# A change to a kernel

A Trainium2 kernel in raw Bass. Each change is traced through the code before it is run; then its result is given, and at the end why.

## The inputs

From the reference program:

~~~python
D_MODEL = 1024
BATCH = 1
SEQ = 512
DEPTH = 4
CHUNK = 64
N_MIXERS = 3
EPS = 1e-6
N_FOX = (DEPTH + 2) // 3
N_S5 = (DEPTH + 1) // 3
N_POOL = DEPTH // 3
FOX_HEADS = 16
FOX_HEAD_DIM = D_MODEL // FOX_HEADS
Q_BLOCK = 128
FOX_IN = 3 * D_MODEL + FOX_HEADS
FORGET_BIAS_CENTER = 3.0
S5_GROUP = 16
S5_GROUPS = D_MODEL // S5_GROUP
S5_STATE = 64
S5_DT_MIN = 1e-3
S5_DT_MAX = 1e-1
POOL_WINDOWS = (2, 4, 8, 16)
POOL_GROUPS = len(POOL_WINDOWS)
POOL_WIDTH = D_MODEL // POOL_GROUPS
D_FF = -(-8 * D_MODEL // (3 * 256)) * 256
F32 = jnp.float32
DEPTH_2 = 2
MLA_HEADS = 8
QK_NOPE_DIM = 64
QK_ROPE_DIM = 32
V_HEAD_DIM = 64
Q_LORA_RANK = 256
KV_LORA_RANK = 128
QK_HEAD_DIM = QK_NOPE_DIM + QK_ROPE_DIM
D_ATTN = MLA_HEADS * V_HEAD_DIM
ROPE_THETA = 10000.0
SSD_HEADS = 8
SSD_HEAD_DIM = 64
SSD_GROUPS = 2
SSD_STATE = 128
CONV_WIDTH = 4
CHUNK_2 = 128
D_SSD = SSD_HEADS * SSD_HEAD_DIM
D_CONV = D_SSD + 2 * SSD_GROUPS * SSD_STATE
D_MIX = D_ATTN + D_SSD
N_MOD = 6
def setup_inputs(seed=0):
    out = dict(first_inputs(seed))
    for name, value in second_inputs(seed + 1).items():
        if name != "x":
            out[name + "_2"] = value
    return out
def setup_inputs(seed=0):
    import zlib
    import numpy as np
    out = dict(_drawn_inputs(seed))
    spreads = {}
    factors = {'s5_a_re': 8.0,
     'pool_b': 8.0,
     'norm2_w_2': 2.722,
     'b_ada_2': 3.353,
     'q_a_norm_w_2': 8.0,
     'kv_a_norm_w_2': 8.0,
     'q_nope_norm_w_2': 8.0,
     'q_pe_norm_w_2': 8.0,
     'k_nope_norm_w_2': 8.0,
     'k_pe_norm_w_2': 8.0,
     'conv_b_2': 8.0,
     'd_skip_2': 3.04,
     'ssd_norm_w_2': 3.938}
    for name, (base, spread) in spreads.items():
        noise = np.random.default_rng([zlib.crc32(name.encode()), seed]).standard_normal(out[name].shape)
        drawn = base * np.exp(spread * noise) if base else spread * noise
        out[name] = __import__('jax').numpy.asarray(drawn.astype(out[name].dtype))
    for name, factor in factors.items():
        out[name] = (out[name] * factor).astype(out[name].dtype)
    return out
~~~

## The kernel

This version passes the check below. Parts that the changes do not touch are left out, as marked.

~~~python
import itertools
from contextlib import ExitStack, contextmanager
import numpy as np
import concourse.bass as bass
from concourse import mybir
F32 = mybir.dt.float32
F32R = mybir.dt.float32r
BF16 = mybir.dt.bfloat16
I32 = mybir.dt.int32
ALU = mybir.AluOpType
ACT = mybir.ActivationFunctionType
AX = mybir.AxisListType
P = 128
S = 512
ST = S // P
# ... lines 16 to 41 left out
        self.sem = sem
        self.done = 0
    def at(self, n):
        return n + self.done
SEMAPHORES = """
# ... lines 47 to 52 left out
    cb_ready acsT_ready xdtd_ready bt_ready2 st_ready am_ready decay_ready xdt_ready l_ready sc_ready
# ... lines 54 to 63 left out
        self.sem, self.base, self.k = sem, 0, 0
# ... lines 65 to 77 left out
    at, n = {}, 0
    for name, rows in (("mix", 32), ("ffn", 32), ("final", 8), ("s5_d", 8), ("pool_b", 8), ("pool_s", 8)):
        at[name] = n
# ... lines 81 to 83 left out
        at[name] = n
# ... lines 85 to 87 left out
        at[name] = n
# ... lines 89 to 114 left out
    at, n = {}, 0
    for k, v in parts.items():
        at[k] = (n, n + v.shape[1])
        n += v.shape[1]
    return at, np.concatenate(list(parts.values()), axis=1).astype(np.float32)
# ... lines 120 to 126 left out
class Machine:
# ... lines 128 to 135 left out
        def at(name, floats, shape, dt=F32):
            return nc.alloc_sbuf_tensor_at(name, shape, dt, offset=base + 4 * floats)
# ... lines 138 to 178 left out
        self.both = sb("both", [P, 4 * ST])
# ... lines 180 to 193 left out
        self.ps = ctx.enter_context(nc.psum_tensor("ps", [P, 8, S], F32))
# ... lines 195 to 197 left out
        self.sem = {name: c.sem for name, c in self.counts.items()}
# ... lines 199 to 211 left out
    def at(self, name, n):
        return n + self.counts[name].done
# ... lines 214 to 227 left out
    def keep_warm(self, bank, n):
        for _ in range(n):
            self.nc.tensor.matmul(self.ps[:, bank, :], self.identb[:], self.pastb[:].rearrange("p (a n) -> p a n", a=1).broadcast_to([P, ST, P]), start=True, stop=True)
# ... lines 231 to 297 left out
class Stats:
    def __init__(self, m, known=False):
        self.m, self.known = m, known
    def tensor(self, e):
# ... lines 302 to 305 left out
        if not self.known:
            last.then_inc(m.sem["sums_done"], 1)
            m.keep_warm(6, 3)
# ... lines 309 to 312 left out
        m.keep_warm(7, 15)
# ... lines 314 to 582 left out
        at = lambda tile, n, off=0: flat[:, tile * S + off:tile * S + off + n]
# ... lines 584 to 630 left out
        tr, mm, ps, ident = nc.tensor.transpose, nc.tensor.matmul, m.ps, m.c("ident")
# ... lines 632 to 724 left out
        act, ps = nc.scalar.activation, m.ps
# ... lines 726 to 792 left out
        sm, ps = self.sm, m.ps
# ... lines 794 to 964 left out
    before = after = None
# ... lines 966 to 1287 left out
class SplitDown(Split):
# ... lines 1289 to 1298 left out
    def tensor(self, e):
# ... lines 1300 to 1313 left out
        if self.last:
            m.keep_warm(6, 12)
# ... lines 1316 to 1474 left out
        out, at = m.ps[:, 2 + t % 2, 0:n], slice(t * P, n)
# ... lines 1476 to 1675 left out
        bank = m.ps[:, 2 + t % 2, :]
        mm(bank[:, 0:n], self.up.q(m, s)[:, t * P:n], self.up.k(m, s)[:, 0:n], start=True, stop=False)
        mm(bank[:, t * P:n], m.identb[:], m.futureb[:], start=False, stop=True).then_inc(m.sem["logits_ready"], 1)
class SplitProject(Split):
# ... lines 1680 to 1687 left out
    def tensor(self, e):
# ... lines 1689 to 1700 left out
        m.keep_warm(6, 20)
# ... lines 1702 to 1956 left out
        at = 0 if j == 0 else D_XBC + 256 * (j - 2) if j < 6 else D_ZI + 256 * (j - 6)
# ... lines 1958 to 2044 left out
            e.wait_ge(m.sem["rms_spread"], m.at("rms_spread", 2))
            for k in range(DK):
                last = stt(m.x[:, k, :], m.x[:, k, :], m.col("final", k), m.ps[:, 5, :], ALU.mult, ALU.mult)
            last.then_inc(m.sem["x_scaled"], 1)
            e.wait_ge(m.sem["x_scaled"], m.at("x_scaled", 1))
        self.ahead(e, 1, "vector")
        nc.vector.tensor_scalar(self.sp.y, m.ps[0:MR, 4, :], m.heads[0:MR, 2 * self.l:2 * self.l + 1], None, ALU.add).then_inc(m.sem["sp_y"], 1)
        self.ahead(e, 2, "vector")
        e.wait_ge(m.sem["sp_y"], m.at("sp_y", 1))
        self.sp.vector(e)
        self.ahead(e, 3, "vector")
        def normed(i):
            e.wait_ge(m.sem["lstd_ready"], m.at("lstd_ready", i + 1))
            m.dve(e, nc.vector.reciprocal(self.rs[i][:], self.rs[i][:]))
            for t in ((0, 1), (2,))[i]:
                col = m.col("q_a", 2 * self.l + t) if i == 0 else m.col("kv_a", self.l)
                last = stt(m.lat[:, t, :], m.lat[:, t, :], col, self.rs[i][:], ALU.mult, ALU.mult)
            m.dve(e, last)
        def conv(t):
            if t % 2 == 0:
                e.wait_ge(m.sem["quad_taken"], m.at("quad_taken", 3 + t // 2))
            w = lambda i: m.col("conv_w", (CONVW * self.l + i) * 8 + t)
            o = m.tile(29 + t)
            m.dve(e, nc.vector.tensor_scalar(o, self.pad[:, t, 0:S], w(0), None, ALU.mult))
            for i in range(1, CONVW):
                ins = stt(o, self.pad[:, t, i:i + S], w(i), o, ALU.mult, ALU.add)
                if i < CONVW - 1:
                    m.dve(e, ins)
            ins.then_inc(m.sem["conv_ready"], 1)
        normed(0)
        self.ahead(e, 4, "vector")
        conv(0)
        normed(1)
        self.ahead(e, 5, "vector")
        for t in range(1, 4):
            conv(t)
        self.ahead(e, 6, "vector")
        for t in range(4, 8):
            conv(t)
    def end(self):
        super().end()
        self.norm.end()
        self.sp.end()
        finish(self.m, quad_taken=8, conv_ready=8, pads_clear=1, wf_high=1, wf_low=1, lsq_ready=2, lsq_used=3, lstd_ready=2, x_scaled=self.l == 0)
class Ssd(Stage):
    def __init__(self, m, l):
        super().__init__(m)
        self.l = l
        at = m.tile
        self.adt, self.acs, self.cmask = m.sg[0:MR, 0, 0, :], m.sg[0:MR, 0, 1, :], m.sg[0:MR, 1, 0, :]
        self.dt = m.sg[0:MR, 1, 1, :]
        self.am = [at(20)[0:MR], m.rstd[0:MR, :]]
        self.btok = at(38, 2).rearrange("p g (c n) -> p g c n", c=ST)
        self.cb = [at(40), at(41)]
        self.eh, self.lh, self.sc, self.cth = [at(42), at(43)], [at(44), at(45)], [at(46), at(47)], [at(48), at(49)]
        self.st = [None, at(50), at(51), at(52)]
        self.xdt, self.xdtd = [at(t) for t in range(4)], [at(4 + t) for t in range(4)]
        self.z, self.y = (lambda t: at(16 + t)), (lambda t: at(8 + t))
        self.xs = lambda t: at(29 + t)
        self.bT = lambda g: at(33 + g)
        self.cT = lambda g: at(35 + g)
        sm = m.small
        self.dtT, self.acsT = sm[:, 0:32], sm[:, 32:64]
        self.nacs, self.dec, self.cd = sm[:, 64:96], sm[:, 96:128], sm[:, 128:160]
        self.na = sm[0:MR, 160:161]
    def tensor(self, e):
        m, nc = self.m, self.m.nc
        ident = m.c("ident")
        tr, mm = nc.tensor.transpose, nc.tensor.matmul
        ps = m.ps
        for g in range(2):
            for c in range(ST):
                cs = slice(c * P, (c + 1) * P)
                last = mm(ps[:, g, cs], self.bT(g)[:, cs], self.cT(g)[:, cs], start=True, stop=True)
            last.then_inc(m.sem["cb_done"], 1)
        for g in range(2):
            for c in range(ST):
                last = tr(ps[:, 2 + g, c * P:(c + 1) * P], self.bT(g)[:, c * P:(c + 1) * P], ident)
            last.then_inc(m.sem["bt_done"], 1)
        for c in range(ST):
            for t in range(4):
                last = tr(ps[:, 4 + c, t * P:(t + 1) * P], self.xs(t)[:, c * P:(c + 1) * P], ident)
            last.then_inc(m.sem["xt_done"], 1)
        e.wait_ge(m.sem["acs_ready"], m.at("acs_ready", 1))
        e.wait_ge(m.sem["cb_ready"], m.at("cb_ready", 1))
        for i, src in enumerate((self.dt, self.acs)):
            for c in range(ST):
                last = tr(ps[:, 0, 32 * i + 8 * c:32 * i + 8 * c + 8], src[0:MH, c * P:(c + 1) * P], ident[0:MH, 0:MH])
        last.then_inc(m.sem["rows_turned"], 1)
# ... lines 2134 to 2139 stand in the diff
            if due(c - 1):
                e.wait_ge(m.sem["st_ready"], m.at("st_ready", c - 1))
            for g in range(2):
                last = mm(ps[:, 2 + c % 2, g * 256:(g + 1) * 256], self.btok[:, g, c, :], self.xdtd[c][:, g * 256:(g + 1) * 256], start=True, stop=True)
            last.then_inc(m.sem["st_done"], 1)
        def spread(h):
            b = 6 if h % 2 else 0
            e.wait_ge(m.sem["am_ready"], m.at("am_ready", h + 1))
            if h == 0:
                e.wait_ge(m.sem["decay_ready"], m.at("decay_ready", 1))
            if h == 1:
                e.wait_ge(m.sem["xdt_ready"], m.at("xdt_ready", ST))
            if due(h - 1):
                e.wait_ge(m.sem["l_ready"], m.at("l_ready", h - 1))
            mm(ps[:, b, :], m.ones[0:MH, :], self.am[h % 2][0:MH], start=True, stop=True).then_inc(m.sem["bc_ready"], 1)
            mm(ps[:, b + 1, :], m.ones[32:MR, :], self.am[h % 2][32:MR], start=True, stop=False)
            mm(ps[:, b + 1, :], m.identb[:], m.pastb[:].rearrange("p (a n) -> p a n", a=1).broadcast_to([P, ST, P]), start=False, stop=True).then_inc(m.sem["bm_ready"], 1)
        def out(h):
            bank = 4 + (h // 2) % 2
            e.wait_ge(m.sem["sc_ready"], m.at("sc_ready", h + 1))
            e.wait_ge(m.sem["cth_ready"], m.at("cth_ready", h + 1))
            e.wait_ge(m.sem["st_ready"], m.at("st_ready", ST - 1))
            if h == 0:
                e.wait_ge(m.sem["xdt_ready"], m.at("xdt_ready", ST))
            if due(h // 2 - 1):
                e.wait_ge(m.sem["y_gated"], m.at("y_gated", h // 2 - 1))
            r = 64 * (h % 2)
            for c in range(ST):
                cs, hs = slice(c * P, (c + 1) * P), slice(h * 64, (h + 1) * 64)
                last = mm(ps[r:r + 64, bank, cs], self.xdt[c][:, hs], self.sc[h % 2][:, cs], start=True, stop=c == 0)
                if c:
                    last = mm(ps[r:r + 64, bank, cs], self.st[c][:, hs], self.cth[h % 2][:, cs], start=False, stop=True)
            last.then_inc(m.sem["yh_done"], 1)
        spread(0)
        for h in range(MH):
            if h + 1 < MH:
# ... lines 2176 to 2184 stand in the diff
        act(self.na, m.heads[0:MR, 2 * self.l + 1:2 * self.l + 2], ACT.Exp).then_inc(m.sem["a_ready"], 1)
        for g in range(2):
            e.wait_ge(m.sem["cb_done"], m.at("cb_done", g + 1))
            act(self.cb[g], m.ps[:, g, :], ACT.Copy).then_inc(m.sem["cb_ready"], 1)
        for g in range(2):
            e.wait_ge(m.sem["bt_done"], m.at("bt_done", g + 1))
            act(self.btok[:, g], m.ps[:, 2 + g, :].rearrange("p (c n) -> p c n", c=ST), ACT.Copy).then_inc(m.sem["bt_ready2"], 1)
        e.wait_ge(m.sem["last_spread"], m.at("last_spread", 1))
        act(self.cd, m.ps[:, 1, 0:32], ACT.Exp).then_inc(m.sem["cd_ready"], 1)
        e.wait_ge(m.sem["dec_arg"], m.at("dec_arg", 1))
        act(self.dec, self.dec, ACT.Exp).then_inc(m.sem["decay_ready"], 1)
        for h in range(MH):
            b = 6 if h % 2 else 0
            e.wait_ge(m.sem["bc_ready"], m.at("bc_ready", h + 1))
            if due(h - 1):
                e.wait_ge(m.sem["cth_ready"], m.at("cth_ready", h - 1))
            act(self.eh[h % 2], m.ps[:, b, :], ACT.Exp).then_inc(m.sem["e_ready"], 1)
            e.wait_ge(m.sem["bm_ready"], m.at("bm_ready", h + 1))
            if due(h - 1):
                e.wait_ge(m.sem["sc_ready"], m.at("sc_ready", h - 1))
            for c in range(ST):
                last = act(self.lh[h % 2][:, c * P:(c + 1) * P], m.ps[:, b + 1, c * P:(c + 1) * P], ACT.Exp, bias=self.nacs[:, 8 * c + h:8 * c + h + 1])
            last.then_inc(m.sem["l_ready"], 1)
        for t in range(4):
            e.wait_ge(m.sem["y_gated"], m.at("y_gated", t + 1))
            if due(t - 1):
                e.wait_ge(m.sem["ysq_used"], m.at("ysq_used", t - 1))
            act(m.sq[:, t % 2, :], self.y(t), ACT.Square).then_inc(m.sem["ysq_ready"], 1)
            if t % 2:
                e.wait_ge(m.sem["ysq_used"], m.at("ysq_used", t + 1))
                act(self.eh[t // 2], m.ps[:, 2 + t // 2, :], ACT.Sqrt, bias=m.eps[:, 0:1], scale=1 / 256).then_inc(m.sem["ystd_ready"], 1)
    def gpsimd(self, e):
        m, nc = self.m, self.m.nc
        tt = nc.gpsimd.tensor_tensor
        for h in range(MH):
            g = h // 4
            e.wait_ge(m.sem["e_ready"], m.at("e_ready", h + 1))
            if due(h - 1):
                e.wait_ge(m.sem["yh_done"], m.at("yh_done", h - 1))
            tt(self.cth[h % 2], self.cT(g), self.eh[h % 2], ALU.mult).then_inc(m.sem["cth_ready"], 1)
    def vector(self, e):
        m, nc = self.m, self.m.nc
        tt, ts, stt = nc.vector.tensor_tensor, nc.vector.tensor_scalar, nc.vector.scalar_tensor_tensor
        do = lambda ins: m.dve(e, ins)
        e.wait_ge(m.sem["a_ready"], m.at("a_ready", 1))
        do(nc.vector.memset(self.cmask, 1.0))
        do(nc.vector.memset(self.cmask.rearrange("p (c n) -> p c n", c=ST)[:, :, 0:1], 0.0))
        do(ts(self.na, self.na, -1.0, None, ALU.mult))
        do(ts(self.adt, self.dt, self.na, None, ALU.mult))
        nc.vector.tensor_tensor_scan(self.acs, self.cmask, self.adt, 0.0, ALU.mult, ALU.add).then_inc(m.sem["acs_ready"], 1)
        e.wait_ge(m.sem["rows_turned"], m.at("rows_turned", 1))
        nc.vector.tensor_copy(m.small[:, 0:64], m.ps[:, 0, 0:64]).then_inc(m.sem["acsT_ready"], 1)
        e.wait_ge(m.sem["acsT_ready"], m.at("acsT_ready", 1))
        do(ts(self.nacs, self.acsT, -1.0, None, ALU.mult))
        e.wait_ge(m.sem["cd_ready"], m.at("cd_ready", 1))
        tt(self.dec, m.ps[:, 1, 0:32], self.acsT, ALU.subtract).then_inc(m.sem["dec_arg"], 1)
        wide = lambda a: a.rearrange("p (h a) -> p h a", a=1).broadcast_to([P, MH, 64])
        three = lambda a: a.rearrange("p (h n) -> p h n", h=MH)
        def am(h):
            if due(h - 1):
                e.wait_ge(m.sem["bm_ready"], m.at("bm_ready", h - 1))
            ts(self.am[h % 2], self.acs, m.c("sel")[0:MR, h:h + 1], -1.0, ALU.mult, ALU.mult).then_inc(m.sem["am_ready"], 1)
        am(0)
        am(1)
        for c in range(ST):
            e.wait_ge(m.sem["xt_done"], m.at("xt_done", c + 1))
            tt(three(self.xdt[c]), three(m.ps[:, 4 + c, :]), wide(self.dtT[:, 8 * c:8 * c + 8]), ALU.mult).then_inc(m.sem["xdt_ready"], 1)
        e.wait_ge(m.sem["decay_ready"], m.at("decay_ready", 1))
        e.wait_ge(m.sem["xdt_ready"], m.at("xdt_ready", ST))
        for c in range(ST - 1):
            tt(three(self.xdtd[c]), three(self.xdt[c]), wide(self.dec[:, 8 * c:8 * c + 8]), ALU.mult).then_inc(m.sem["xdtd_ready"], 1)
        for c in range(ST - 1):
            e.wait_ge(m.sem["st_done"], m.at("st_done", c + 1))
            bank = m.ps[:, 2 + c % 2, :]
            if c == 0:
                nc.vector.tensor_copy(self.st[1], bank).then_inc(m.sem["st_ready"], 1)
            else:
                e.wait_ge(m.sem["st_ready"], m.at("st_ready", c))
                do(tt(three(self.st[c + 1]), three(self.st[c]), wide(self.cd[:, 8 * c:8 * c + 8]), ALU.mult))
                tt(self.st[c + 1], self.st[c + 1], bank, ALU.add).then_inc(m.sem["st_ready"], 1)
        def gate(t):
            e.wait_ge(m.sem["yh_done"], m.at("yh_done", 2 * t + 2))
            y = self.y(t)
            do(stt(y, self.xs(t), m.dskip[:, 4 * self.l + t:4 * self.l + t + 1], m.ps[:, 4 + t % 2, :], ALU.mult, ALU.add))
            tt(y, y, self.z(t), ALU.mult).then_inc(m.sem["y_gated"], 1)
        for h in range(MH):
            e.wait_ge(m.sem["l_ready"], m.at("l_ready", h + 1))
            if due(h - 1):
                e.wait_ge(m.sem["yh_done"], m.at("yh_done", h - 1))
            tt(self.sc[h % 2], self.lh[h % 2], self.cb[h // 4], ALU.mult).then_inc(m.sem["sc_ready"], 1)
            if h + 2 < MH:
                am(h + 2)
            if h % 2 == 0 and h:
                gate(h // 2 - 1)
        gate(3)
        for g in range(2):
            e.wait_ge(m.sem["ystd_ready"], m.at("ystd_ready", g + 1))
            do(nc.vector.reciprocal(self.eh[g], self.eh[g]))
            for t in (2 * g, 2 * g + 1):
                last = stt(self.z(t), self.y(t), m.col("ssd_n", 4 * self.l + t), self.eh[g], ALU.mult, ALU.mult)
        do(last)
    def end(self):
        finish(self.m, cb_done=2, bt_done=2, xt_done=ST, acs_ready=1, cb_ready=2, rows_turned=1, acsT_ready=1, last_spread=1,
               xdtd_ready=ST - 1, bt_ready2=2, st_ready=ST - 1, st_done=ST - 1, am_ready=MH, decay_ready=1, xdt_ready=ST, l_ready=MH,
               bc_ready=MH, bm_ready=MH, sc_ready=MH, cth_ready=MH, y_gated=4, yh_done=MH, ysq_ready=4, ysq_used=4,
               a_ready=1, cd_ready=1, dec_arg=1, e_ready=MH, ystd_ready=2)
class LatentUp(Stage):
    n = 2
    N = len(LATENT_TILES)
    def __init__(self, m, l):
        super().__init__(m)
        self.l = l
        self.raw = [m.lat[:, 3, :]] + [m.tile(37 + n) for n in range(1, self.N)]
        self.pe, self.turned = [m.tile(48 + i) for i in range(3)], [m.tile(51 + i) for i in range(3)]
        self.tok_v = m.tile(20, 4)
        self.packed = m.arena[:, 51 * S:54 * S]
    @staticmethod
    def q(m, h):
        return m.tile(h)[0:QH]
    @staticmethod
    def k(m, h):
        return m.tile(8 + h)[0:QH]
    def load(self, j, slot):
        d = self.m.d
        if j == 0:
            return [(slot[:, 0:1536].rearrange("p (k n) -> p k n", k=2), d["w_q_up_2"][self.l].rearrange("(k p) n -> p k n", p=P))]
        src = d["w_kv_up_2"][self.l].rearrange("p (h n) -> p h n", h=MH)
        return [(slot[:, 512 * i:512 * i + 512].rearrange("p (h n) -> p h n", h=MH), src[:, :, NOPE * i:NOPE * i + NOPE]) for i in range(2)]
    def gather(self, n):
        r, w = LATENT_TILES[n]
        a = 30 - r if w == NOPE else 62 + 28 - r
        return self.m.c("gather")[:, a:a + 32]
    def square(self, n):
        return self.m.sg[:, n // 2 % 2, n % 2, :]
    def tensor(self, e):
        m, nc = self.m, self.m.nc
        mm, ps = nc.tensor.matmul, m.ps
        nope, pe = (self.packed[:, a:b].rearrange("p (k n) -> p k n", k=2) for a, b in ((0, 1024), (1024, 1536)))
        wk, wv = (m.w[(self.c0 + 1) % 2][:, 512 * i:512 * i + 512] for i in range(2))
# ... lines 2324 to 2329 stand in the diff
            if n == 4:
                self.landed(e, 1, (self.c0 + 1) % 2)
            if n >= 5:
                e.wait_ge(m.sem["raw_taken"], m.at("raw_taken", n - 4))
            out = ps[:, n % 4, :]
            if n < 3:
                for k in range(2):
                    last = mm(out, pe[:, k, P * n - P:P * n], m.lat[:, k, :], start=k == 0, stop=k == 1)
            else:
                i = (n - 3) // 2
                if n % 2:
                    for k in range(2):
                        last = mm(out, nope[:, k, P * i:P * i + P], m.lat[:, k, :], start=k == 0, stop=k == 1)
                else:
                    last = mm(out, wk[:, P * i:P * i + P], m.lat[:, 2, :], start=True, stop=True)
            last.then_inc(m.sem["raw_ready"], 1)
            if n >= 3:
                stats(n - 3)
        for n in range(self.N - 3, self.N):
            stats(n)
        for t in range(ST):
            if t >= 2:
                e.wait_ge(m.sem["lv_taken"], m.at("lv_taken", t - 1))
            last = mm(ps[:, 4 + t % 2, :], m.lat[:, 2, t * P:(t + 1) * P], wv, start=True, stop=True)
# ... lines 2354 to 2359 stand in the diff
            if i == 0:
                e.wait_ge(m.sem["lv_taken"], m.at("lv_taken", ST))
            if i == 2:
                e.wait_ge(m.sem["rot_taken"], m.at("rot_taken", 1))
            mm(ps[:, 4 + i % 2, :], m.c("rot"), self.pe[i], start=True, stop=True).then_inc(m.sem["rot_done"], 1)
        for n in range(self.N):
            if n < 4:
                e.wait_ge(m.sem["raw_taken"], m.at("raw_taken", self.N - 1))
            else:
                e.wait_ge(m.sem["normed"], m.at("normed", n - 3))
# ... lines 2370 to 2375 stand in the diff
        for n in range(self.N):
            if n:
                e.wait_ge(m.sem["raw_ready"], m.at("raw_ready", n))
            if n >= 4:
                e.wait_ge(m.sem["isq_used"], m.at("isq_used", n - 3))
            act(self.square(n), m.ps[:, n % 4, :] if n else self.raw[0], ACT.Square).then_inc(m.sem["isq_ready"], 1)
        e.wait_ge(m.sem["isq_used"], m.at("isq_used", self.N))
        act(m.std[0:32, :], m.ps[0:32, 6, :], ACT.Sqrt, bias=m.eps[0:32, 0:1]).then_inc(m.sem["stat_std"], 1)
        for t in range(2):
            e.wait_ge(m.sem["lv_done"], m.at("lv_done", t + 1))
            act(self.tok_v[:, t, :], m.ps[:, 4 + t % 2, :], ACT.Copy).then_inc(m.sem["lv_taken"], 1)
        e.wait_ge(m.sem["stat_inv"], m.at("stat_inv", 1))
        act(m.stat2[0:32, :], m.std[0:32, :], ACT.Copy).then_inc(m.sem["stat_high"], 1)
        for t in range(2, 4):
            if t < ST - 1:
                e.wait_ge(m.sem["lv_done"], m.at("lv_done", t + 1))
            else:
                e.wait_ge(m.chunk_done, self.c0 + 2)
            act(self.tok_v[:, t, :], m.ps[:, 4 + t % 2, :], ACT.Copy).then_inc(m.sem["lv_taken"], 1)
        e.wait_ge(m.sem["key_turned"], m.at("key_turned", 1))
        for h in range(MH):
            last = act(self.k(m, h)[NOPE:QH, :], self.pe[0][0:ROPE, :], ACT.Copy)
        m.acts(e, last)
    def gpsimd(self, e):
        m, nc = self.m, self.m.nc
        self.landed(e, 0, self.c0 % 2)
        src = m.w[self.c0 % 2][:, 0:1536].rearrange("p (a n) -> p a n", a=2 * MH)
        nc.gpsimd.tensor_copy(self.packed[:, 1024:1536].rearrange("p (a n) -> p a n", a=2 * MH), src[:, :, NOPE:QH]).then_inc(m.sem["packed"], 1)
        nc.gpsimd.tensor_copy(self.packed[:, 0:1024].rearrange("p (a n) -> p a n", a=2 * MH), src[:, :, 0:NOPE]).then_inc(m.sem["packed"], 1)
        for i in range(3):
            e.wait_ge(m.sem["rot_done"], m.at("rot_done", i + 1))
            nc.gpsimd.tensor_tensor(self.pe[i], self.pe[i], m.rope[:, 0, :], ALU.mult).then_inc(m.sem["cos_done"], 1)
    def vector(self, e):
        m, nc = self.m, self.m.nc
        tt, stt = nc.vector.tensor_tensor, nc.vector.scalar_tensor_tensor
        for n in range(1, self.N):
            e.wait_ge(m.sem["isq_ready"], m.at("isq_ready", n + 1))
            nc.vector.tensor_copy(self.raw[n], m.ps[:, n % 4, :]).then_inc(m.sem["raw_taken"], 1)
        e.wait_ge(m.sem["stat_std"], m.at("stat_std", 1))
        nc.vector.reciprocal(m.std[0:32, :], m.std[0:32, :]).then_inc(m.sem["stat_inv"], 1)
        e.wait_ge(m.sem["stat_high"], m.at("stat_high", 1))
        nc.vector.tensor_tensor(m.stat2[32:64, :], m.std[0:32, :], m.stat2[0:32, :].bitcast(F32), ALU.subtract).then_inc(m.sem["stat_ready"], 1)
        e.wait_ge(m.sem["raw_taken"], m.at("raw_taken", self.N - 1))
        def turn(i):
            e.wait_ge(m.sem["rot_done"], m.at("rot_done", i + 1))
            tt(self.turned[i], m.rope[:, 1, :], m.ps[:, 4 + i % 2, :], ALU.mult).then_inc(m.sem["rot_taken"], 1)
        def add(i):
            e.wait_ge(m.sem["rot_taken"], m.at("rot_taken", i + 1))
            e.wait_ge(m.sem["cos_done"], m.at("cos_done", i + 1))
            if i == 0:
                tt(self.pe[0], self.pe[0], self.turned[0], ALU.add).then_inc(m.sem["key_turned"], 1)
                return
            for r in range(4):
                rows = slice(ROPE * r, ROPE * r + ROPE)
                last = tt(self.q(m, 4 * (i - 1) + r)[NOPE:QH, :], self.pe[i][rows, :], self.turned[i][rows, :], ALU.add)
            return last
        for n in range(self.N):
            e.wait_ge(m.sem["stat_spread"], m.at("stat_spread", n + 1))
            bank = m.ps[:, n % 4, :]
            if n < 3:
                stt(self.pe[n], self.raw[n], m.col("qp" if n else "kp", self.l), bank, ALU.mult, ALU.mult).then_inc(m.sem["normed"], 1)
                continue
            i, key = (n - 3) // 2, (n - 3) % 2
            w = m.col("kn" if key else "qn", self.l)
            for r in range(2):
                rows = slice(NOPE * r, NOPE * r + NOPE)
                out = (self.k if key else self.q)(m, 2 * i + r)[0:NOPE, :]
                last = stt(out, self.raw[n][rows, :], w[rows, :], bank[rows, :], ALU.mult, ALU.mult)
            last.then_inc(m.sem["normed"], 1)
            if 4 <= n < 7:
                turn(n - 4)
            if 7 <= n < 10:
                add(n - 7)
        e.wait_ge(m.sem["normed"], m.at("normed", self.N))
    def end(self):
        n = self.N
        finish(self.m, raw_taken=n - 1, raw_ready=n - 1, isq_ready=n, isq_used=n, lv_taken=ST, lv_done=ST - 1, stat_ready=1, stat_inv=1, stat_high=1,
               stat_std=1, normed=n, stat_spread=n, rot_taken=3, rot_done=3, cos_done=3, key_turned=1, packed=2)
class TwoStats:
    def __init__(self, m):
        self.m = m
    def tensor(self, e):
# ... lines 2458 to 2463 left out
        m.keep_warm(6, 8)
# ... lines 2465 to 2469 left out
        m.keep_warm(7, 12)
# ... lines 2471 to 2569 left out
        a.after, b.before = b, a
# ... lines 2571 to 2602 left out
        att.after, proj.before = proj, att
# ... lines 2604 to 2630 left out
~~~

## The check

Each version is built for the chip and then run in the instruction-level simulator with its race detector on. The run must end, and the outputs must be finite and agree with the reference within bounds. A version can fail by a data race, a semaphore race, a deadlock, NaN or inf, wrong values, a read of memory that it has not written, or a refusal by the build. The simulator fills memory that was never written with NaN and refuses most reads of bytes that still belong to an earlier tile. The race detector takes semaphore waits and drains, with what follows from them, as order. Queue order serves between TensorE's matmuls and transposes, except in the row-tile case below; on another engine it does not order a compute instruction's write after an earlier compute instruction's read, whatever the distance. It also counts as data races, when nothing orders them, two engines on one PSUM bank and 32-partition quadrant, reads included; two matmuls from different row tiles of one tiling mode into one bank and quadrant; and two Pool instructions in which different Q7 cores both read or both write the same 16 partitions, the cores being counted from each operand's start partition. A wait on an engine's compute instruction covers its earlier compute instructions. Most reads of SBUF or PSUM bytes last written under another tensor's name are refused, padding included.

## Change 1, to the kernel above

~~~diff
--- before.py
+++ after.py
@@ -2134,6 +2134,8 @@
         e.wait_ge(m.sem["acsT_ready"], m.at("acsT_ready", 1))
         e.wait_ge(m.sem["cb_ready"], m.at("cb_ready", 2))
         mm(ps[:, 1, 0:32], m.c("last"), self.acsT, start=True, stop=True).then_inc(m.sem["last_spread"], 1)
+        e.wait_ge(m.sem["xdt_ready"], m.at("xdt_ready", ST))
+        m.keep_warm(7, 10)
         for c in range(ST - 1):
             e.wait_ge(m.sem["xdtd_ready"], m.at("xdtd_ready", c + 1))
             e.wait_ge(m.sem["bt_ready2"], m.at("bt_ready2", 2))
@@ -2176,9 +2178,12 @@
                 spread(h + 1)
             out(h)
         for t in range(4):
+            if t > 1:
+                m.keep_warm(7, 4)
             e.wait_ge(m.sem["ysq_ready"], m.at("ysq_ready", t + 1))
             last = mm(ps[:, 2 + t // 2, :], m.ones[:], m.sq[:, t % 2, :], start=t % 2 == 0, stop=t % 2 == 1)
             last.then_inc(m.sem["ysq_used"], 1)
+        m.keep_warm(7, 20)
     def scalar(self, e):
         m, nc = self.m, self.m.nc
         act = nc.scalar.activation
@@ -2324,6 +2329,7 @@
         def stats(n):
             e.wait_ge(m.sem["isq_ready"], m.at("isq_ready", n + 1))
             mm(ps[0:32, 6, :], self.gather(n), self.square(n), start=n == 0, stop=n == self.N - 1).then_inc(m.sem["isq_used"], 1)
+        m.keep_warm(7, 20)
         for n in range(1, self.N):
             if n == 1 or n == 3:
                 e.wait_ge(m.sem["packed"], m.at("packed", 1 + n // 3))
@@ -2354,6 +2360,7 @@
             if t < ST - 1:
                 last.then_inc(m.sem["lv_done"], 1)
         last.then_inc(m.chunk_done, 2)
+        m.keep_warm(7, 12)
         e.wait_ge(m.sem["stat_ready"], m.at("stat_ready", 1))
         def rotate(i):
             e.wait_ge(m.sem["normed"], m.at("normed", i + 1))
@@ -2370,6 +2377,9 @@
             mm(ps[:, n % 4, :], m.spread[:, n * P:(n + 1) * P], m.stat2[0:64, :], start=True, stop=True).then_inc(m.sem["stat_spread"], 1)
             if 3 <= n < 6:
                 rotate(n - 3)
+            if n >= 6:
+                m.keep_warm(7, 2)
+        m.keep_warm(7, 30)
     def scalar(self, e):
         m, nc = self.m, self.m.nc
         act = nc.scalar.activation
~~~

### Trace

1. The hunks, in order.
 - Hunk 1 (`Ssd.tensor`): after the `last_spread` matmul, TensorE waits `xdt_ready` at ST = 4, then issues `m.keep_warm(7, 10)`.
 - Hunk 2 (`Ssd.tensor`, tail): four warm matmuls into bank 7 before t = 2 and before t = 3, and twenty at the end.
 - Hunk 3 (`LatentUp.tensor`): twenty into bank 7 before the raw loop.
 - Hunk 4: twelve after the `chunk_done` increment.
 - Hunk 5: two after each n >= 6 spread, and thirty at the end.
 - No semaphore increment, tile or shape changes.

2. What a warm matmul touches. `keep_warm` writes `self.ps[:, bank, :]`, one 2 KiB bank of 512 fp32, with `start=True, stop=True`, and reads `identb` and `pastb`. `Ssd.spread` already reads the same two operands in the same broadcast form, so legality and SBUF content raise nothing new. Who writes them first is in omitted lines, but `Stats` already calls this method. The output is discarded, so the questions are readers of bank 7, open groups there, and the new wait.

3. Hunk 1, the bank. `last = tr(ps[:, 4 + c, ...])` puts c = 3 in bank 7. VectorE reads it in `tt(three(self.xdt[c]), three(m.ps[:, 4 + c, :]), ...)`, incrementing `xdt_ready`. Could a warm matmul overwrite bank 7 before that read ends? The fourth increment belongs to c = 3, and the new wait asks for exactly four. The read is finished, and VectorE makes no other read of bank 7 at that point.

4. Hunk 1, the wait. Does VectorE need anything from TensorE beyond this point to reach the fourth `xdt_ready`?
 - It waits `a_ready`, `rows_turned`, its own `acsT_ready`, then `cd_ready`. ScalarE gives `cd_ready` after `cb_done`, `bt_done` and `last_spread`.
 - `last_spread` is incremented on the line just above the new wait; the other two are earlier still.
 - `am(0)` and `am(1)` could at most ask `bm_ready` for 0 at h = 1; h = 0 gives -1, which holds nothing back.
 - `xt_done` 1 to 4 were issued earlier.
 - `decay_ready` and `st_done` are needed only after the xdt loop. No cycle.

5. After hunk 1, `spread(0)` uses banks 0 and 1; `spread(1)` uses 6 and 7. Its first bank 7 matmul starts at partition 32, while the warm one spans all 128 rows. Is this a row-tile conflict? The stated conflict is between different row tiles of one tiling mode; a full-array matmul is not another 32-row tile. TensorE order serves, since the Trainium skill's PSUM page says matmuls start and complete in program order. The new `start=True` group sets its own bits over whatever the warm matmuls left.

6. Hunk 2. The last foreign reads of bank 7 are ScalarE's four `act(self.lh[h % 2]...)` for h = 7, incrementing `l_ready` to 8. VectorE waits `l_ready` 8 before the multiply that makes `sc_ready` 8, and `out(7)` waits `sc_ready` 8 on TensorE. The warm matmuls come after `out(7)`, so they are ordered through VectorE. For t = 2 the warm group precedes `start=True` in bank 3; for t = 3 it falls inside bank 3's open group. Would it clear those bits? The PSUM page confines `first_mm` clearing to the output's own bank, here 7, so bank 3 keeps its partial sum. ScalarE's concurrent Sqrt at t = 1 reads bank 2, and VectorE's gates read banks 4 and 5.

7. Hunk 3. Which stage precedes `LatentUp` is in omitted lines; the tile maps (Ssd's result in 16 to 19, left alone here) fit Ssd coming just before. Ssd's bank 7 reads are closed in step 6. Inside `LatentUp`, raw outputs use `n % 4`, banks 0 to 3; `stats` accumulates in bank 6, rows 0:32; `lv` and `rot` use 4 and 5. Bank 7 has no reader in this stage.

8. Hunk 4. After `chunk_done` += 2, ScalarE may copy banks 4 and 5 and read bank 6; none meets bank 7. The increment sits on the V matmul bound to `last`, since `keep_warm` returns nothing that is rebound.

9. Hunk 5. For n = 6, `normed` is waited at 3 and the spread goes to bank 2 while VectorE reads banks 0 to 3 and rot banks 4 and 5. The last n adds two, then thirty follow, all in bank 7. A later bank 7 reader waiting on a later TensorE write covers these matmuls.

10. Weighing. The riskiest access is the first `keep_warm(7, 10)` against VectorE's read of transposed xs; the added `xdt_ready` wait at ST closes it. The omitted stage order is the only remainder. The forecast is a pass.

Verdict before the run: it passes the check (chance of passing: 93 in 100).

### Result

The version passed the check. It also gave the right result on a Trainium2 chip.

## Why change 1 passed

A near version failed with a data race:

~~~text
PsumBankConflict: PSUM bank conflict (core 0): DVE READ(ps) and the earlier PE WRITE(ps) both use PSUM bank 7, partitions 0-31, and nothing orders them: the earlier instruction is PE instruction #10803 and engine DVE is only synchronized with PE instructions through #10789.
Prior Instruction I-17507 :  PE Matmult out=[dt.float32@ps_set+3584:[[4096, 128], [1, 512]]] in=[dt.bfloat16@pastb_set:[[128, 128], [0, 4], [1, 128]], dt.bfloat16@identb_set:[[128, 128], [1, 128]]] start_tensor_calc=True stop_tensor_calc=True tile_size=(128, 128) tile_position=(0, 0) 
[cut]
~~~

From that version to this one:

~~~diff
--- before.py
+++ after.py
@@ -2126,5 +2126,4 @@
                 last = tr(ps[:, 4 + c, t * P:(t + 1) * P], self.xs(t)[:, c * P:(c + 1) * P], ident)
             last.then_inc(m.sem["xt_done"], 1)
-        m.keep_warm(7, 6)
         e.wait_ge(m.sem["acs_ready"], m.at("acs_ready", 1))
         e.wait_ge(m.sem["cb_ready"], m.at("cb_ready", 1))
@@ -2136,5 +2135,6 @@
         e.wait_ge(m.sem["cb_ready"], m.at("cb_ready", 2))
         mm(ps[:, 1, 0:32], m.c("last"), self.acsT, start=True, stop=True).then_inc(m.sem["last_spread"], 1)
-        m.keep_warm(7, 14)
+        e.wait_ge(m.sem["xdt_ready"], m.at("xdt_ready", ST))
+        m.keep_warm(7, 10)
         for c in range(ST - 1):
             e.wait_ge(m.sem["xdtd_ready"], m.at("xdtd_ready", c + 1))
~~~

The place most at risk is bank 7 in `Ssd.tensor`. The `c = 3` transposes of xs land in `ps[:, 4 + c, ...]`, bank 7, and VectorE takes them out with `tt(three(self.xdt[c]), three(m.ps[:, 4 + c, :]), ...)`. That read is what `keep_warm(7, 10)` could destroy.

What keeps it right is `e.wait_ge(m.sem["xdt_ready"], m.at("xdt_ready", ST))`: the fourth increment comes from the `c = 3` read, so the warm writes start after it.

The near version had `m.keep_warm(7, 14)` with no wait. Before its xdt loop VectorE had waited `cd_ready`, which follows `last_spread`. So PE #10789 is likely the `last_spread` matmul and #10803 the last of the 14 that follow it. That attribution rests on the count, 10803 - 10789 = 14.

The earlier `keep_warm(7, 6)` was a separate fault. TensorE completes matmuls in order, and VectorE reads bank 7 only after `rows_turned`, issued after the six. Those six therefore overwrote the `c = 3` transposes in bank 7 every time, without being the unordered pair. The new version drops them.

The deciding rule is in the message: two engines on one PSUM bank and 32-partition quadrant must be ordered. The PSUM page says that two such accesses at the same time raise a hardware error.

The trace in hindsight. Step 3 decided it: bank 7 holds the `c = 3` transposes and the wait asks for the fourth `xdt_ready`, given by their last reader. Step 4 rightly found no cycle, since `last_spread` is incremented before the new wait; its reading of `due` rests on a left-out definition. Step 6 recounts correctly: `l_ready` 8, `sc_ready` 8, then `out(7)`, with the t = 3 warm group inside bank 3's open group. Step 7's order of stages and step 9's remark on later bank 7 readers rest on left-out lines. The pass shows that neither hid a fault the checker sees, though not the order itself, and the given chip run gave the right result.

To carry over. When filler matmuls are added into a PSUM bank, find the last read of real data in that bank by another engine and, where no all-engine barrier stands between that read and the filler, check that TensorE waits on that read's own increment, or on one that follows from it as `sc_ready` follows `l_ready`; waiting on an earlier step of the chain, or only on TensorE order, does not protect it.
